# A change to a kernel

A Trainium2 kernel in raw Bass. Each change is traced through the code before it is run; then its result is given, and at the end why.

## The inputs

From the reference program:

~~~python
D_MODEL = 1024
BATCH = 1
SEQ = 256
DEPTH = 2
GRID_W = 64
CTX_LEN = 256
N_MIXERS = 4
Q_BLOCK = 128
ROPE_BASE = 10000.0
EPS = 1e-6
ADA_CHUNKS = 6
RET_HEADS = 4
RET_DK = D_MODEL // RET_HEADS
RET_DV = 2 * RET_DK
RET_CHUNK = 128
DIFF_HEADS = 8
DIFF_DH = D_MODEL // (2 * DIFF_HEADS)
DIFF_DV = 2 * DIFF_DH
NA_HEADS = 16
NA_DH = D_MODEL // NA_HEADS
NA_WIN_H = 8
NA_WIN_W = 16
MLA_HEADS = 16
MLA_Q_RANK = 256
MLA_KV_RANK = 128
MLA_NOPE = 64
MLA_ROPE = 32
MLA_V = 64
MLA_QK = MLA_NOPE + MLA_ROPE
FFN_HIDDEN = -(-8 * D_MODEL // (3 * 256)) * 256
CHUNK = 64
D_FF = 4096
LN_EPS = 1e-5
NORM_EPS = 1e-6
H_A = 4
DK_A = 128
DV_A = 128
CONV_K = 4
A_QK = H_A * DK_A
A_V = H_A * DV_A
H_B = 4
D_B = 128
B_PREV = 8
REL_CLIP = 128
B_W = H_B * D_B
H_C = 8
HKV_C = 2
G_C = H_C // HKV_C
D_C = 64
WINDOW = 128
C_PREV = WINDOW // CHUNK
C_Q = H_C * D_C
C_KV = HKV_C * D_C
N_BRANCH = 3
IN_SPLITS = (A_QK, A_QK, A_V, H_A, H_A, A_V, B_W, B_W, B_W, C_Q, C_KV, C_KV)
D_IN = sum(IN_SPLITS)
def setup_inputs(seed=0):
    out = dict(first_inputs(seed))
    for name, value in second_inputs(seed + 1).items():
        if name != "x":
            out[name + "_2"] = value
    return out
def setup_inputs(seed=0):
    import zlib
    import numpy as np
    out = dict(_drawn_inputs(seed))
    spreads = {}
    factors = {'ret_norm_g': 8.0,
     'diff_q_norm_g': 8.0,
     'diff_k_norm_g': 8.0,
     'diff_lambda': 8.0,
     'diff_subln_g': 25.116,
     'b_in_2': 8.0,
     'a_log_2': 4.779,
     'gdn_norm_g_2': 44.279,
     'rel_bias_2': 29.55,
     'sinks_2': 30.62,
     'b_gate_2': 8.0}
    for name, (base, spread) in spreads.items():
        noise = np.random.default_rng([zlib.crc32(name.encode()), seed]).standard_normal(out[name].shape)
        drawn = base * np.exp(spread * noise) if base else spread * noise
        out[name] = jnp.asarray(drawn.astype(out[name].dtype))
    for name, factor in factors.items():
        out[name] = (out[name] * factor).astype(out[name].dtype)
    return out
~~~

## The kernel

This version passes the check below. Parts that the changes do not touch are left out, as marked.

~~~python
import math
from contextlib import ExitStack
import numpy as np
import concourse.bass as bass
from concourse import mybir
F32 = mybir.dt.float32
F32R = mybir.dt.float32r
ALU = mybir.AluOpType
ACT = mybir.ActivationFunctionType
AX = mybir.AxisListType.X
P = 128
D = 1024
DC = D // P
T = 256
TT = 2 * T
CTX, LAT = slice(0, T), slice(T, TT)
# ... lines 17 to 19 left out
FFN_B = 22
FF_B = 32
LAMBDA_INIT = 0.8 - 0.6 * math.exp(-0.3)
ALPHA = 4.0 ** 0.25
LAYERS2 = 2
CH = 64
RAW, SPLIT = 4, 2
# ... lines 27 to 29 left out
FIRST = [("ada", ADA_FIRST, 0), ("ret_qkv", 16, 16), ("ret_g", 8, 8), ("ret_out", 8, 4), ("ffn_in0", 22, 22), ("ffn_out0", 11, 2),
         ("diff_in", 12, 20), ("diff_out", 4, 4), ("ffn_in1", 22, 22), ("ffn_out1", 11, 2)]
LAYER = [("ff1_in", 32, 32), ("ff1_out", 16, 4), ("w_in", 18, 18), ("w_gate", 12, 12), ("w_br", 6, 12),
# ... lines 33 to 37 left out
NORMS = 4 + 3 * LAYERS2
# ... lines 39 to 42 left out
    for name, tiles, groups in phases:
# ... lines 44 to 46 left out
PH = {**starts(FIRST, 0, 0), **starts(LAYER, N1, G1)}
# ... lines 48 to 55 left out
def build(nc, ws, xt, col1, row1, col2, row2, relb, cst, ret_cst, ret_dist, c64, crow, aw, lnrow, out):
    KB = 1024
    base = -(-nc.sbuf_base // 64) * 64
    def at(name, shape, kb, dtype=F32):
        return nc.alloc_sbuf_tensor_at(name, shape, dtype, offset=base + int(kb * KB) // 32 * 32)
# ... lines 61 to 63 left out
    X = at("X", [P, DC, TT], 48)
# ... lines 65 to 72 left out
    ident, ones, ones64, rot_ret, rot_diff, swap64 = (cs[:, i, :] for i in range(6))
# ... lines 74 to 86 left out
    AR = 106
# ... lines 88 to 90 left out
    SQ = at("SQ", [P, DC, TT], AR)
    SQ_RET = at("SQ_RET", [P, DC, TT], AR + 64)
    SQ_LAT = at("SQ_LAT", [P, DC, T], AR + 64)
    QK = at("QK", [P, 16, TT], AR)
    V = at("V", [P, RET_H, 4, TT], AR + 32)
    DM = at("DM", [P, RET_H, 4, T], AR + 64)
# ... lines 97 to 103 stand in the diff
    y_lo = at("y_lo", [P, 16, TT], AR, F32R)
    gs = at("gs", [P, 2, TT], AR + 84)
    gp = at("gp", [P, 2, TT], AR + 88)
    hid_hi = at("hid_hi", [P, FFN_B, TT], AR, F32R)
    hid_lo = at("hid_lo", [P, FFN_B, TT], AR + 44, F32R)
# ... lines 109 to 111 left out
    x_tok = at("x_tok", [P, 2, D], AR + 101.5)
    ln_rows = [at("ln1_rows", [P, 2, D], AR), at("ln2_rows", [P, 2, D], AR + 64)]
    rowsum = at("rowsum", [P, 2, 2], 103.65)
    negmu = at("negmu", [P, 2], 103.6875)
# ... lines 116 to 121 stand in the diff
    P1 = at("P1", [P, 2, TT], AR + 48)
# ... lines 123 to 184 left out
    with ExitStack() as ctx:
        ps = ctx.enter_context(nc.psum_tensor("ps", [P, 8, 512], F32))
        def sem(name):
            return ctx.enter_context(nc.semaphore(name))
        raw_full = [sem(f"raw_full{s}") for s in range(RAW)]
        (hi_done, lo_done, tile_used, sums_taken, mod_ready, tables_in, params_in, layer_used,
         x_in, silu_c_ready, operand_ready, silu_ready) = map(sem, (
            "hi_done", "lo_done", "tile_used", "sums_taken", "mod_ready", "tables_in", "params_in",
            "layer_used", "x_in", "silu_c_ready", "operand_ready", "silu_ready"))
        (sq_ready, square_sum, std_ready, scaled, normed, lgam_linear, lgam_curve,
# ... lines 195 to 203 stand in the diff
         so_std) = map(sem, (
            "lam_dot", "lam_exp", "qk_ready", "qk_sq", "qk_sums", "qk_sums_taken", "qk_std", "drot_ready", "drot_taken", "s_ready", "s_max", "s_exp", "s_prob", "s_turned", "s_copied", "so_ready",
            "so_taken", "so_sq", "so_sum", "so_var", "so_std"))
        (kswap_ready, kswap_taken, conv_silu, n_sq, n_sum, n_var, n_std,
         b_s, b_max, b_exp, b_prob, b_turned, b_copied, b_o, b_taken, bias_ready) = map(sem, (
# ... lines 209 to 218 left out
        waits_passed, ada_turned, cond_ready, cols_in, tables_ready, consts_in = map(sem, ("waits_passed", "ada_turned", "cond_ready", "cols_in", "tables_ready", "consts_in"))
        go_copied, block_ready = map(sem, ("go_copied", "block_ready"))
        (kc_in, za_in, conv_qk, conv_v, ba_in, ba_twice, gates_ready, k_taken, v_turned, v_taken) = map(sem, (
            "kc_in", "za_in", "conv_qk", "conv_v", "ba_in", "ba_twice", "gates_ready", "k_taken", "v_turned",
            "v_taken"))
        uu_ready = sem("uu_ready")
        half_done = sem("half_done")
        part_done, x_ready, hi_half, first_hi, sq_added = map(sem, (
            "part_done", "x_ready", "hi_half", "first_hi", "sq_added"))
        y_part, mu_ready, rstd_ready, z_ready, part_mu, s0_ready, z_turned, x_turned, x_copied, rows_in, m_ready = map(sem, (
# ... lines 229 to 234 stand in the diff
        d_ready = sem("d_ready")
        aT_full = [sem(f"aT_full{n}") for n in range(2)]
        aT_used, c_rows_in, c_rows_ready = map(sem, ("aT_used", "c_rows_in", "c_rows_ready"))
        (logit_in, dist_in, lam_in, band_in, mod_scaled, za_ready) = map(sem, (
            "logit_in", "dist_in", "lam_in", "band_in", "mod_scaled", "za_ready"))
        block = ctx.enter_context(nc.Block())
        def tiles(phase, layer, eng, body, first=0, count=None, per=4):
            n0, _, total = PH[phase]
            count = total - first if count is None else count
            turns = count // per
            done = 0
            if turns > 1:
                with eng.Fori(0, turns) as i:
                    for u in range(per):
                        body(i, u, n0 + first + u, i * (per // 4) + layer * (NL // 4))
# ... lines 250 to 261 stand in the diff
            return slice(T + q * P, T + q * P + P) if q < 2 else slice((q - 2) * P, (q - 1) * P)
        def group(phase, layer, g):
            return layer * GL + g + PH[phase][1]
        def raw_slot(s):
            return s % RAW
        def pair(phase, g):
            return 2 * ((PH[phase][1] + g) % 2)
        HALVES = [slice(0, 64), slice(64, P)]
        BESIDE_HEADS = [10] * 4 + [14] * 4 + [8] * 2
# ... lines 271 to 278 left out
        def _(sp):
            sp.dma_start(cols1[:], col1).then_inc(cols_in, 16)
            for n in range(RAW):
                sp.dma_start(raw[:, n], ws[n]).then_inc(raw_full[n], 16)
            sp.dma_start(X[:], xt).then_inc(x_in, 16)
            with sp.Fori(0, TILES // 4 - 1) as i:
                for u in range(4):
# ... lines 286 to 294 stand in the diff
            pool.dma_start(lgam[:], row1[:, 0:8]).then_inc(logit_in, 16)
            pool.wait_ge(tile_used, ADA_FIRST - 1 + SPLIT)
            pool.dma_start(c_rows[:], crow.rearrange("p (a b) -> p a b", b=D)).then_inc(c_rows_in, 16)
            pool.dma_start(dist[:], ret_dist).then_inc(dist_in, 16)
            pool.dma_start(rope_r[:], ret_cst).then_inc(tables_in, 16)
            pool.wait_ge(sums_taken, group("ffn_out0", 0, 2) + 2)
            pool.wait_ge(aT_used, len(ADA_HALVES))
            pool.dma_start(rope_d[:], cst[:, 768:1280].rearrange("p (a b) -> p a b", b=T)).then_inc(tables_in, 16)
            pool.dma_start(lamv[:], row1[:, 8:264].rearrange("p (a b) -> p a b", b=64)).then_inc(lam_in, 16)
            pool.wait_ge(sums_taken, group("ffn_out1", 0, 2) + 2)
# ... lines 305 to 310 left out
            for layer in range(LAYERS2):
# ... lines 312 to 322 left out
                pool.wait_ge(tile_used, layer * NL + PH["ff1_out"][0] + 5 + SPLIT)
                pool.dma_start(ln_rows[0][:], lnrow[bass.ds(layer * 2, 1)].rearrange("a p k c -> (a p) k c")
                               ).then_inc(rows_in, 16)
                pool.wait_ge(sc_v, layer * 4 + 4)
# ... lines 327 to 332 stand in the diff
            def pass_wait():
                pe.sem_inc(waits_passed)
            def product(out_, blk, s, rhs_hi, rhs_lo, start, stop):
                mm(out_, w_hi[:, s % SPLIT, blk], rhs_hi, start=start, stop=False)
                mm(out_, w_hi[:, s % SPLIT, blk], rhs_lo, start=False, stop=False)
                return mm(out_, w_lo[:, raw_slot(s), blk], rhs_hi, start=False, stop=stop)
# ... lines 339 to 342 left out
            def wait_tile(s, turn):
                pe.wait_ge(lo_done, turn * 4 + s + 1)
            def wide(phase, layer, rhs_hi, rhs_lo, width, first=0, count=None, ring=False, blocks=None, early=None):
# ... lines 346 to 348 left out
                def body(i, u, s, turn):
# ... lines 350 to 370 left out
            def wide_both(phase, layer, rhs, first=0, count=None, blocks=None):
                def body(i, u, s, turn):
                    wait_tile(s, turn)
                    pe.wait_ge(sums_taken, group(phase, layer, i * 4 + first + u - 1))
                    for n in range(2 * DC):
                        c, mi = (n // 2, n % 2) if blocks is not None else (n % DC, n // DC)
                        if blocks is not None and mi == 0:
                            pe.wait_ge(block_ready, blocks + c + 1)
                            pass_wait()
                        o, blk = ps[:, ring(first + u) + mi, :], mi * DC + c
                        mm(o.rearrange("p (a b) -> p a b", b=T), w_hi[:, s % SPLIT, blk], rhs[:, :, c, :], start=c == 0, stop=False)
                        ins = mm(o[:, 0:T], w_lo[:, raw_slot(s), blk], rhs[:, 0, c, :], start=False, stop=c == DC - 1)
                    ins.then_inc(tile_used, 1)
# ... lines 384 to 387 left out
            def values(phase, layer, x_hi, x_lo, nblk, first, count, after=None):
                def body(i, u, s, turn):
                    wait_tile(s, turn)
                    pe.wait_ge(sums_taken, group(phase, layer, i * 4 + first + u + (1 if nblk == 4 else -1)))
                    b = pair(phase, first + u) if nblk == 4 else bank(phase, first + u)
                    for kb in range(nblk):
                        o = ps[:, b + kb // 2, (kb % 2) * T:(kb % 2 + 1) * T].rearrange("p (a b) -> p a b", b=P)
                        for c in range(DC):
                            tok = slice(kb * P, kb * P + P)
                            ins = product_rows(o, slice(c, 16, DC), s, x_hi[:, c, tok], x_lo[:, c, tok],
                                               c == 0, c == DC - 1)
                    ins.then_inc(tile_used, 1)
                    if after is not None:
                        after(u)
                tiles(phase, layer, pe, body, first, count, per=4 if after is None else 16)
            def deep(phase, layer, rhs_hi, rhs_lo, width, parts, complete, early=None):
                def body(i, u, s, turn):
                    wait_tile(s, turn)
                    q = u % parts
                    if q == 0:
                        pe.wait_ge(sums_taken, group(phase, layer, u // parts + 1))
                    if u == parts - 1:
                        pe.wait_ge(operand_ready, complete)
                        pass_wait()
                    b = pair(phase, u // parts)
                    for mi in range(2):
                        if mi and early is not None:
                            early(u)
                        for c in range(DC):
                            ins = product(ps[:, b + mi, 0:width], mi * DC + c, s, rhs_hi[:, q * DC + c, :],
# ... lines 418 to 436 stand in the diff
                        for ci in range(2):
                            ins = product(ps[:, m, 0:width], ci * DC + m, s, hid_hi[:, 20 + ci, cols],
                                          hid_lo[:, 20 + ci, cols], False, ci == 1)
# ... lines 440 to 448 stand in the diff
                for c in some:
                    pe.wait_ge(sq_ready, q * DC + c + 1)
                    pass_wait()
                    ins = mm(ps[:, bank_, 0:width], ones, sq[:, c, 0:width], start=c == 0, stop=c == DC - 1)
                if c == DC - 1:
                    ins.then_inc(square_sum, 1)
            def added_squares(q, width, sq, number):
                pe.wait_ge(sq_added, number)
                pass_wait()
                mm(ps[:, 5, 0:width], ones, sq[:, 0, 0:width], start=True, stop=False)
            def rows_out(phase, layer, x_hi, x_lo, ready, low):
                total = PH[phase][2]
                def body(i, u, s, turn):
                    wait_tile(s, turn)
                    ready(u)
                    if u < total - 1:
                        order = [(ci, tb, cg) for ci in range(2) for tb in range(2) for cg in range(2)]
                    else:
                        order = [(ci, tb, cg) for tb in range(2) for cg in range(2) for ci in range(2)]
                    for ci, tb, cg in order:
                        tok = slice(tb * P, tb * P + P)
                        o = ps[:, low + tb + 2 * cg, :].rearrange("p (a b) -> p a b", b=P)
                        k = 2 * u + ci
                        ins = product_rows(o, slice(8 * ci + 4 * cg, 8 * ci + 4 * cg + 4), s, x_hi[:, k, tok], x_lo[:, k, tok],
                                           k == 0, k == 2 * total - 1)
                        if u == total - 1 and ci == 1 and (tb, cg) != (1, 1):
                            ins.then_inc(y_part, 1)
                    ins.then_inc(tile_used, 1)
                tiles(phase, layer, pe, body, per=16)
            def ff_out(phase, in_phase, layer, complete):
                def ready(u):
# ... lines 480 to 486 left out
            def turned_norm(n):
                pe.wait_ge(z_ready, n * 3 + 1)
                pass_wait()
                for c in range(DC):
                    nc.tensor.transpose(ps[:, 4 + 2 * (c % 2), (c // 2) * P:(c // 2 + 1) * P], x_tok[:, 0, c * P:c * P + P], ident)
                for c in (0, 2, 4, 6, 1, 3, 5, 7):
                    if c < 2:
                        pe.wait_ge(z_ready, n * 3 + 2 + c)
                        pass_wait()
                    ins = nc.tensor.transpose(ps[:, 5 + 2 * (c % 2), (c // 2) * P:(c // 2 + 1) * P], x_tok[:, 1, c * P:c * P + P],
                                              ident)
                    if c in (6, 7):
                        ins.then_inc(z_turned, 1)
# ... lines 500 to 537 left out
            ada_turn(ADA_FIRST - 1, 7)
            pe.wait_ge(mod_ready, ADA_FIRST)
# ... lines 540 to 557 stand in the diff
                        ins = mm(ps[:, 4 + kb // 2, (kb % 2) * T:(kb % 2 + 1) * T],
                                 QK[:, 8 + 2 * h + c, own * P:own * P + P], QK[:, 2 * h + c, cols],
                                 start=c == 0, stop=c == 1)
# ... lines 561 to 570 stand in the diff
            pe.wait_ge(sums_taken, group("ret_qkv", 0, 16) + 2)
            def head_turned(j):
                pe.wait_ge(ho_normed, j + 1)
                if j:
                    pe.wait_ge(ho_copied, j)
                for b in range(4):
                    ins = nc.tensor.transpose(ps[:, 2 if j < 12 else 7, b * P:b * P + P], nrm[:, j % 2, b * P:b * P + P], ident)
                ins.then_inc(ho_turned, 1)
# ... lines 579 to 594 left out
            pe.wait_ge(ho_copied, 12)
# ... lines 596 to 598 left out
            squares(1, slice(0, TT), range(6, DC), SQ_RET)
# ... lines 600 to 607 stand in the diff
                    w, k = u // 5, u % 5
                    s = PH["diff_in"][0] + 3 * w + (0, 1, 1, 2, 2)[k]
                    if k in (0, 1, 3):
                        wait_tile(s, 0)
                    pe.wait_ge(sums_taken, group("diff_in", 0, u) + 1)
                    b = u % 2
                    if u == 0:
                        for c in range(DC):
                            pe.wait_ge(block_ready, 2 * DC + c + 1)
# ... lines 617 to 800 left out
            squares(3, LAT, range(6, DC), SQ_LAT)
            wide_both("ffn_in1", 0, h_both[:, :, :, LAT], 0, 1, blocks=3 * DC)
# ... lines 803 to 810 stand in the diff
                    pass_wait()
                wide_both("ff1_in", layer, l_both, 0, 1, blocks=layer * 3 * DC + 4 * DC)
                for tb in range(2):
# ... lines 814 to 1081 left out
                turned_norm(layer * 3 + 1)
                wide_both("ff2_in", layer, l_both, 0, 1, blocks=layer * 3 * DC + 6 * DC)
                have(5)
# ... lines 1085 to 1091 stand in the diff
            def split_hi(s, turn):
                act.wait_ge(raw_full[raw_slot(s)], turn * 16 + 16 * (s // 4 + 1))
# ... lines 1094 to 1109 left out
            def squares(q, cols, some, sq):
                for c in some:
                    fn(sq[:, c, 0:cols.stop - cols.start], X[:, c, cols], ACT.Square).then_inc(sq_ready, 1)
# ... lines 1113 to 1120 left out
            def rms_root(q, width, bank_=5):
# ... lines 1122 to 1124 left out
                fn(rr[:, 0:width], rr[:, 0:width], ACT.Exp, scale=-0.5).then_inc(std_ready, 1)
# ... lines 1126 to 1128 left out
                return ps[:, 4 + 2 * (c % 2):6 + 2 * (c % 2), (c // 2) * P:(c // 2 + 1) * P]
# ... lines 1130 to 1136 stand in the diff
                act.drain()
                fn(inv_std[:, 0:1], inv_std[:, 0:1], ACT.Ln, scale=1.0 / D, bias=eps_col[:, 1:2])
                act.drain()
                fn(inv_std[:, 0:1], inv_std[:, 0:1], ACT.Exp, scale=-0.5).then_inc(rstd_ready, 1)
# ... lines 1141 to 1143 left out
                act.wait_ge(sums_taken, group(phase, layer, 4) + 2)
                fn(unused[:, 512:D], x_tok[:, 1, 512:D], ACT.Square, bias=lnt[:, 0:1], accum_out=lnt[:, 5:6])
                act.drain()
                act.wait_ge(mu_ready, n * 2 + 2)
# ... lines 1148 to 1153 stand in the diff
                    act.wait_ge(z_turned, n * 2 + 2)
                    fn(x_pair(c), turned_pair(c), ACT.Identity, scale=cols2[:, g + c:g + c + 1], bias=cols2[:, b + c:b + c + 1])
                    act.drain()
                def high(c):
                    if c % 2 == 0:
                        act.wait_ge(x_even, n * 3 + c // 2)
                    nc.scalar.copy(l_hi[:, c, :], X[:, c, LAT]).then_inc(normed, 1)
# ... lines 1161 to 1177 left out
            def swiglu(phase, layer, dst, width, number, first=0, count=None):
                def body(i, u, s, turn):
                    b = pair(phase, u)
                    act.wait_ge(tile_used, turn * 4 + s + 1 + SPLIT)
                    act.wait_ge(sums_taken, group(phase, layer, i * 4 + first + u + 1))
                    fn(dst[:, u % 2, 0:width], ps[:, b, 0:width], ACT.Silu).then_inc(silu_ready, 1)
                    split_hi(s + SPLIT, turn)
                    next_aT((FFN_IN_ADA + FFN_OUT_ADA)[u + 1])
                def body_both(i, u, s, turn):
                    b, own = ring(first + u), (first + u) % 2
# ... lines 1188 to 1244 left out
            def split_ada(phase, plan):
                def body(i, u, s, turn):
                    split_hi(s + SPLIT, turn)
# ... lines 1248 to 1253 stand in the diff
                if u == 1:
# ... lines 1255 to 1262 left out
            tiles("ret_qkv", 0, act, ret_decays, 0, 2 * RET_H, per=2 * RET_H)
            tiles("ret_qkv", 0, act, split_ada("ret_qkv", RET_QKV_ADA[8:] + [0]), 2 * RET_H, per=16)
            logs_and_exps()
            def head_copy(j):
                h, q = j // 4, j % 4
                act.wait_ge(ho_turned, j + 1)
                to = QK[:].rearrange("p (x y) t -> p x y t", x=2)[:, :, 2 * h:2 * h + 2, query_cols(q)]
# ... lines 1270 to 1293 left out
            last = PH["ret_out"][0] + 7 + SPLIT
# ... lines 1295 to 1304 left out
            tiles("ffn_out0", 0, act, split_ada("ffn_out0", FFN_OUT_ADA), 0, 10, per=16)
# ... lines 1306 to 1405 left out
            for layer in range(LAYERS2):
# ... lines 1407 to 1520 left out
                split_halves("w_out", layer)
                layer_norm(layer * 3 + 1, "w_out", layer, 1)
# ... lines 1523 to 1530 stand in the diff
                                 nc.vector.tensor_copy)
# ... lines 1532 to 1536 left out
            def ada_halves(many):
                for _ in range(many):
# ... lines 1539 to 1547 left out
                    if n % 16 == 15:
                        dve.drain()
                        some = mod[:, l, b - 15:b + 1, :]
# ... lines 1551 to 1556 left out
            def each(phase, layer, take, first=0, count=None, per=4, split_first=False, ada=None):
                def body(i, u, s, turn):
                    if split_first:
                        split_lo(s + SPLIT, turn)
                    dve.wait_ge(tile_used, turn * 4 + s + 1 + SPLIT)
                    take(i, u)
                    if not split_first:
                        split_lo(s + SPLIT, turn)
                    if ada is not None:
                        ada_halves(ada[u])
# ... lines 1567 to 1571 left out
            def next_lo(q, s, half, own=None, own_hi=None):
# ... lines 1573 to 1576 left out
                own, own_hi = (raw_slot(s), s % SPLIT) if own is None else (own, own_hi)
                some = slice(8 * half, 8 * half + 8)
# ... lines 1579 to 1584 left out
            def norm(q, cols, hi, lo, sq, then=None):
                width = cols.stop - cols.start
                dve.wait_ge(std_ready, q + 1)
                for c in range(DC + 2):
                    if c < DC:
                        tt(sq[:, c, 0:width], X[:, c, cols], rr[:, 0:width], ALU.mult).then_inc(scaled, 1)
# ... lines 1591 to 1593 left out
                copy(small[:, 15:16], small[:, 14:15]).then_inc(operand_ready, 1)
            def add_squares(q, width, sq):
                dve.wait_ge(sq_ready, q * DC + 6)
                tt(sq[:, 0:2, 0:width], sq[:, 0:2, 0:width], sq[:, 2:4, 0:width], ALU.add)
                dve.drain()
# ... lines 1599 to 1605 stand in the diff
                    stt(x, ps[:, (4 if phase == "w_out" else 0) + tb + 2 * cg, :], factor, x, ALU.mult, ALU.add, accum_out=rowsum[:, tb, cg:cg + 1]
                        ).then_inc(sums_taken, 1)
                def mean(tb):
                    dve.drain()
                    ts(negmu[:, tb:tb + 1], rowsum[:, tb, 0:1], rowsum[:, tb, 1:2], -1.0 / D, ALU.add, ALU.mult
# ... lines 1611 to 1620 stand in the diff
                dve.wait_ge(y_part, n * 3 + 3)
                add(1, 0)
                dve.drain()
                ts(lnt[:, 0:1], rowsum[:, 1, 0:1], -2.0 / D, None, ALU.mult).then_inc(part_mu, 1)
                dve.wait_ge(tile_used, turn * 4 + last + 1 + SPLIT)
# ... lines 1626 to 1633 stand in the diff
                ts(lnt[:, 2:3], lnt[:, 4:5], 1.0 / D, LN_EPS / ALPHA ** 2, ALU.mult, ALU.add)
                dve.drain()
# ... lines 1636 to 1641 stand in the diff
                    ts(z, z, negmu[:, 1:2], inv_std[:, 1:2], ALU.add, ALU.mult).then_inc(z_ready, 1)
# ... lines 1643 to 1680 left out
            def swiglu(phase, layer, gates, prods, hi, lo, width, number, ada=None, first=0, count=None, after=None):
                def take(i, u):
# ... lines 1683 to 1687 left out
                    blk = bass.ds(i * 4 + first + u, 1)
# ... lines 1689 to 1785 left out
            ts(rr[:, 0:8], small[:, 0:8], 1.0, None, ALU.add).then_inc(lgam_linear, 1)
# ... lines 1787 to 1794 left out
            dve.drain()
# ... lines 1796 to 1802 stand in the diff
                tt(expd[:, :, 2:4], expd[:, :, 2:4], dist[:, 2:4, 2:4], ALU.mult)
# ... lines 1804 to 1816 left out
            def rotate(x, sums, cos, sin, tmp):
                tt(tmp[:, 0], x, cos, ALU.mult)
# ... lines 1819 to 1825 stand in the diff
                    ALU.mult, ALU.mult)
                stt(att[:, h % 2, 4:6, :], ps[:, 6, :].rearrange("p (a c) -> p a c", c=T), 0.0625, DM[:, h, 2:4],
# ... lines 1828 to 1840 stand in the diff
                h, q = j // 4, j % 4
                if q == 2 and h < 3:
                    decays(h + 1)
                dve.wait_ge(ho_ready, j + 1)
# ... lines 1845 to 1847 left out
                nc.vector.bn_aggr(sx[:, 6:8], sx[:, 0:6]).then_inc(ho_var, 1)
                dve.wait_ge(ho_std, j + 1)
# ... lines 1850 to 1853 left out
            def take_g(i, u):
                dve.wait_ge(silu_ready, i * 4 + u + 1)
                for mi in range(2):
                    blk = i * 8 + 2 * u + mi
                    own = i * 4 + 2 * (u // 2) + 8 * (u % 2) + mi
# ... lines 1859 to 1881 left out
            last = PH["ret_out"][0] + 7
# ... lines 1883 to 1888 left out
            def ffn_out(phase, layer, number, parts, ada=None):
                each(phase, 0, lambda i, u: None, 0, 10, ada=ada)
                for m in range(DC):
                    if m < DC - 1:
                        dve.wait_ge(part_done, number * (DC - 1) + m + 1)
                    else:
                        dve.wait_ge(tile_used, PH[phase][0] + 11 + SPLIT)
                    add_gated(layer, 5, m, ps[:, m, :], parts).then_inc(x_ready, 1)
                    if number == 1 and 2 <= m < DC - 1:
                        first_lo(m - 2)
                dve.drain()
                copy(small[:, 15:16], small[:, 14:15]).then_inc(sums_taken, 2)
# ... lines 1901 to 2043 left out
            last = PH["diff_out"][0] + 3
# ... lines 2045 to 2051 left out
            def first_lo(c):
                dve.wait_ge(first_hi, c + 1)
                tt(l_lo[:, c, :], X[:, c, LAT], l_hi[:, c, :].bitcast(F32), ALU.subtract).then_inc(block_ready, 1)
# ... lines 2055 to 2058 left out
            dve.drain()
            copy(small[:, 15:16], small[:, 14:15]).then_inc(operand_ready, 1)
# ... lines 2061 to 2067 stand in the diff
                ff_out("ff1_out", 0, 0)
                def conv_step(st):
# ... lines 2070 to 2283 left out
                def part(t, g):
                    return t[:, 4 * g:4 * g + 4, :]
# ... lines 2286 to 2422 left out
    both = np.stack([a.reshape(8, P, -1, P), b.reshape(8, P, -1, P)], 0)
# ... lines 2424 to 2434 left out
def constants():
# ... lines 2436 to 2454 left out
    ang = pos * f[:, None]
# ... lines 2456 to 2461 left out
    cst = np.concatenate([ident, ones, ones64, partner(P), partner(32), swap, np.cos(ang), np.sin(ang),
# ... lines 2463 to 2469 stand in the diff
    fwd = np.where(ctx_key, T + t - l, np.maximum(t - j, 0))
    bwd = np.where(ctx_key, T - t + l, np.maximum(j - t, 0))
# ... lines 2472 to 2484 left out
def kernel(**inp):
# ... lines 2486 to 2529 left out
    for l in range(LAYERS2):
        bi = a["b_in_2"][l]
        fm = np.concatenate([bi[:1536], bi[1544:3080], bi[3592:4232]])
        col2.append(np.concatenate([columns(a[n][l]) for n in ("ln1_g_2", "ln1_b_2", "ln2_g_2", "ln2_b_2",
                                                               "ln3_g_2", "ln3_b_2")]
                                   + [columns(fm), columns(a["b_gate_2"][l]), columns(a["conv_w_2"][l]),
                                      columns(a["gdn_norm_g_2"][l]),
                                      columns(np.concatenate([bi[1536:1544], np.zeros(P - 8, f32)]))], 1))
        row2.append(np.concatenate([spread(v) for v in (bi[3080:3592], bi[4232:4360], bi[1536:1544],
                                                        a["a_log_2"][l], a["dt_bias_2"][l], a["sinks_2"][l])], 1))
        bias = a["rel_bias_2"][l][:, rel]
        relb.append(np.concatenate([bias[:, :P, :P], bias[:, P:]], 2).transpose(1, 0, 2))
# ... lines 2542 to 2548 stand in the diff
    arrays = {f"in_{k}": np.ascontiguousarray(v) for k, v in arrays.items()}
# ... lines 2550 to 2557 stand in the diff
~~~

## The check

Each version is built for the chip and then run in the instruction-level simulator with its race detector on. The run must end, and the outputs must be finite and agree with the reference within bounds. A version can fail by a data race, a semaphore race, a deadlock, NaN or inf, wrong values, a read of memory that it has not written, or a refusal by the build. The simulator fills memory that was never written with NaN and refuses most reads of bytes that still belong to an earlier tile.

## Change 1, to the kernel above

~~~diff
--- before.py
+++ after.py
@@ -97,7 +97,8 @@
     rope_r = at("rope_r", [P, 2, 2, T], AR + 80)
     dist = at("dist", [P, 4, 4, T], AR + 32)
     expd = at("expd", [P, 2, 4, T], AR + 48)
-    rtmp = at("rtmp", [P, 2, 2, T], AR + 84)
+    rtmp = at("rtmp", [P, 2, T], AR + 84)
+    partner_r = at("partner_r", [P, 2, 2, T], AR + 86)
     att = at("att", [P, 2, 6, T], AR + 84)
     nrm = at("nrm", [P, 2, TT], AR + 96)
     y_hi = at("y_hi", [P, 16, TT], AR + 32, F32R)
@@ -116,6 +117,8 @@
     inv_std = at("inv_std", [P, 2], 103.71875)
     lnt = at("lnt", [P, 8], 103.75)
     unused = at("unused", [P, D], 99, mybir.dt.bfloat16)
+    last_rows = at("last_rows", [P, 2, D], AR + 64)
+    y_tok = at("y_tok", [P, 2, D], AR + 72)
     QK1 = at("QK1", [P, 12, TT], AR)
     V1 = at("V1", [P, 4, D], AR + 24)
     E1 = at("E1", [P, 2, 2, TT], AR + 40)
@@ -195,9 +198,9 @@
          decays_exp, decays_ready, lgam_ready) = map(sem, (
             "sq_ready", "square_sum", "std_ready", "scaled", "normed",
             "lgam_linear", "lgam_curve", "decays_exp", "decays_ready", "lgam_ready"))
-        (rot_ready, rot_taken, att_ready, att_decayed, ho_ready, ho_var, ho_std, ho_normed, ho_turned, ho_copied,
+        (rot_ready, att_ready, att_decayed, ho_ready, ho_var, ho_std, ho_normed, ho_turned, ho_copied,
          ada_taken) = map(sem, (
-            "rot_ready", "rot_taken", "att_ready", "att_decayed", "ho_ready", "ho_var", "ho_std", "ho_normed",
+            "rot_ready", "att_ready", "att_decayed", "ho_ready", "ho_var", "ho_std", "ho_normed",
             "ho_turned", "ho_copied", "ada_taken"))
         (lam_dot, lam_exp, qk_ready, qk_sq, qk_sums, qk_sums_taken, qk_std, drot_ready, drot_taken,
          s_ready, s_max, s_exp, s_prob, s_turned, s_copied, so_ready, so_taken, so_sq, so_sum, so_var,
@@ -229,6 +232,7 @@
             "y_part", "mu_ready", "rstd_ready", "z_ready", "part_mu", "s0_ready", "z_turned", "x_turned", "x_copied", "rows_in",
             "m_ready"))
         x_even = sem("x_even")
+        y_ready = sem("y_ready")
         low_ready, halves_added = sem("low_ready"), sem("halves_added")
         shifted = sem("shifted")
         unit_done = sem("unit_done")
@@ -250,12 +254,13 @@
                 done = turns * per
             for u in range(done, count):
                 body(0, u, n0 + first + u, layer * (NL // 4))
-        RET_QKV_ADA = [0, 2, 1, 2, 1, 2, 1, 2, 1, 1, 1, 1, 1, 0, 0, 0]
+        RET_QKV_ADA = [0, 2, 1, 1, 1, 1, 1, 1, 2, 2, 2, 1, 1, 0, 0, 0]
         RET_G_ADA = [1] * 8
         RET_OUT_ADA = [1, 1, 1, 1, 2, 1, 1, 0]
         FFN_IN_ADA = [2, 1] * 11
         FFN_OUT_ADA = [2, 2, 2, 2, 2, 2, 2, 1, 0, 0, 0]
         HO_BANK = [0, 1, 3] * 4 + [4, 5, 6, 4]
+        OUT_PARTS = [(0, slice(0, D)), (1, slice(0, 512)), (1, slice(512, D))]
         def score_bank(r):
             return 4 if r < 13 else 4 + 2 * (r % 2)
         def query_cols(q):
@@ -286,9 +291,10 @@
                     sp.wait_ge(tile_used, i * 4 + u + 1 + SPLIT)
                     sp.dma_start(raw[:, u], ws[bass.ds(i * 4 + u + 4, 1)].rearrange("a p b c -> (a p) b c")
                                  ).then_inc(raw_full[u], 16)
-            sp.wait_ge(block_ready, DC * (NORMS + 1))
-            sp.dma_start(out, X[:, :, LAT]).then_inc(out_done, 16)
-            sp.wait_ge(out_done, 16)
+            for n, (tb, some) in enumerate(OUT_PARTS):
+                sp.wait_ge(y_ready, n + 1)
+                sp.dma_start(out[:, tb, some], y_tok[:, tb, some]).then_inc(out_done, 16)
+            sp.wait_ge(out_done, 16 * len(OUT_PARTS))
         @block.gpsimd
         def _(pool):
             pool.dma_start(cs[:], cst[:, 0:768].rearrange("p (a b) -> p a b", b=P)).then_inc(consts_in, 16)
@@ -327,6 +333,9 @@
                 pool.dma_start(ln_rows[1][:], lnrow[bass.ds(layer * 2 + 1, 1)].rearrange("a p k c -> (a p) k c")
                                ).then_inc(rows_in, 16)
                 pool.wait_ge(rows_in, layer * 32 + 32)
+            pool.wait_ge(sums_taken, group("ff2_in", LAYERS2 - 1, 5) + 2)
+            pool.dma_start(last_rows[:], lnrow[bass.ds(2 * LAYERS2, 1)].rearrange("a p k c -> (a p) k c")
+                           ).then_inc(rows_in, 16)
         @block.tensor
         def _(pe):
             mm = nc.tensor.matmul
@@ -418,19 +427,31 @@
                                           rhs_lo[:, q * DC + c, :], q == 0 and c == 0, q == parts - 1 and c == DC - 1)
                     ins.then_inc(tile_used, 1)
                 tiles(phase, layer, pe, body, per=4 * parts)
-            def ffn_out(phase, cols, number, after=None):
+            def ffn_out(phase, cols, ready, after=None):
                 width = cols.stop - cols.start
+                s0 = PH[phase][0]
+                def part(t, blocks):
+                    for ci in range(2):
+                        for m in blocks:
+                            ins = product(ps[:, m, 0:width], ci * DC + m, s0 + t, hid_hi[:, 2 * t + ci, cols],
+                                          hid_lo[:, 2 * t + ci, cols], t == 0 and ci == 0, False)
+                    return ins
+                pe.wait_ge(sums_taken, group(phase, 0, 0))
+                for t in range(2):
+                    wait_tile(s0 + t, 0)
+                    part(t, range(4, DC))
                 pe.wait_ge(sums_taken, group(phase, 0, 2))
-                def body(first):
-                    def run(i, u, s, turn):
-                        wait_tile(s, turn)
-                        for ci in range(2):
-                            blk = bass.ds(i * 8 + 2 * (u + first) + ci, 1)
-                            for m in range(DC):
-                                ins = product(ps[:, m, 0:width], ci * DC + m, s, hid_hi[:, blk, cols], hid_lo[:, blk, cols],
-                                              first == 0 and ci == 0, False)
-                        ins.then_inc(tile_used, 1)
-                    return run
+                for t in range(2):
+                    part(t, range(4)).then_inc(tile_used, 1)
+                pe.wait_ge(operand_ready, ready)
+                def body(i, u, s, turn):
+                    wait_tile(s, turn)
+                    for ci in range(2):
+                        blk = bass.ds(i * 8 + 2 * (u + 2) + ci, 1)
+                        for m in range(DC):
+                            ins = product(ps[:, m, 0:width], ci * DC + m, s, hid_hi[:, blk, cols], hid_lo[:, blk, cols],
+                                          False, False)
+                    ins.then_inc(tile_used, 1)
                 def last(i, u, s, turn):
                     wait_tile(s, turn)
                     for m in range(DC):
@@ -440,9 +461,7 @@
                         ins.then_inc(part_done if m < DC - 1 else tile_used, 1)
                         if after is not None and m >= 3:
                             after(m - 3)
-                tiles(phase, 0, pe, body(0), 0, 1)
-                tiles(phase, 0, pe, body(1), 1, 8)
-                tiles(phase, 0, pe, body(9), 9, 1)
+                tiles(phase, 0, pe, body, 2, 8)
                 tiles(phase, 0, pe, last, 10, 1)
             def squares(q, cols, some, sq, bank_=5):
                 width = cols.stop - cols.start
@@ -540,18 +559,11 @@
             wide("ret_qkv", 0, h_hi, h_lo, TT, 0, 4, blocks=0)
             pe.wait_ge(operand_ready, 1)
             wide("ret_qkv", 0, h_hi, h_lo, TT, 4, 4)
-            def rotated(r):
-                if r == 0:
-                    pe.wait_ge(sums_taken, group("ret_qkv", 0, 8) + 2)
-                if r >= 4:
-                    pe.wait_ge(rot_taken, r - 3)
-                mm(ps[:, 4 + r % 4, :].rearrange("p (a b) -> p a b", b=T), rot_ret, QK[:, 2 * r:2 * r + 2, LAT],
-                   start=True, stop=True).then_inc(rot_ready, 1)
             def ret_scores(h, part):
                 if part == 0 and h:
                     pe.wait_ge(att_decayed, h)
                 elif part == 0:
-                    pe.wait_ge(rot_taken, 8)
+                    pe.wait_ge(sums_taken, group("ret_qkv", 0, 8) + 2)
                 for kb in range(3 * part, 3 * part + 3):
                     own, cols = (kb, LAT) if kb < 4 else (kb - 4, CTX)
                     for c in range(2):
@@ -561,10 +573,7 @@
                 if part:
                     ins.then_inc(att_ready, 1)
             def beside_value(u):
-                if u < 4:
-                    rotated(2 * u)
-                    rotated(2 * u + 1)
-                elif u == 5:
+                if u == 5:
                     ret_scores(0, 0)
                     ret_scores(0, 1)
             values("ret_qkv", 0, h_hi, h_lo, 4, 8, 8, after=beside_value)
@@ -600,8 +609,7 @@
             wide("ffn_in0", 0, h_hi, h_lo, TT, 0, 4, blocks=DC)
             pe.wait_ge(operand_ready, 3)
             wide("ffn_in0", 0, h_hi, h_lo, TT, 4)
-            pe.wait_ge(operand_ready, 4)
-            ffn_out("ffn_out0", slice(0, TT), 0, lambda c: squares(2, slice(0, TT), [c], SQ, 0))
+            ffn_out("ffn_out0", slice(0, TT), 4, lambda c: squares(2, slice(0, TT), [c], SQ, 0))
             squares(2, slice(0, TT), range(5, DC), SQ, 0)
             def projection():
                 for u in range(20):
@@ -803,8 +811,7 @@
             pe.wait_ge(operand_ready, 7)
             wide_both("ffn_in1", 0, h_both[:, :, :, LAT], 1, 1)
             wide_both("ffn_in1", 0, h_both[:, :, :, LAT], 2)
-            pe.wait_ge(operand_ready, 8)
-            ffn_out("ffn_out1", slice(0, T), 1)
+            ffn_out("ffn_out1", slice(0, T), 8)
             for layer in range(LAYERS2):
                 def have(k):
                     pe.wait_ge(operand_ready, layer * 7 + 9 + k)
@@ -1085,7 +1092,8 @@
                 wide_both("ff2_in", layer, l_both, 1, 3)
                 wide_both("ff2_in", layer, l_both, 4)
                 ff_out("ff2_out", "ff2_in", layer, layer * 7 + 15)
-                turned_norm(layer * 3 + 2)
+                if layer < LAYERS2 - 1:
+                    turned_norm(layer * 3 + 2)
         @block.scalar
         def _(act):
             fn = nc.scalar.activation
@@ -1130,7 +1138,7 @@
             def split_halves(phase, layer):
                 for half in range(2):
                     next_hi(0, PH[phase][0] + PH[phase][2] - 2 + SPLIT, layer * (NL // 4), half)
-            def layer_norm(n, phase, layer, j):
+            def layer_norm(n, phase, layer, j, final=False):
                 s, turn = PH[phase][0] + PH[phase][2] - 1 + SPLIT, layer * (NL // 4)
                 act.wait_ge(mu_ready, n * 2 + 1)
                 fn(unused[:], x_tok[:, 0], ACT.Square, bias=negmu[:, 0:1], accum_out=inv_std[:, 0:1])
@@ -1148,6 +1156,8 @@
                 fn(inv_std[:, 1:2], lnt[:, 5:6], ACT.Ln, scale=1.0 / D, bias=lnt[:, 6:7])
                 act.drain()
                 fn(inv_std[:, 1:2], inv_std[:, 1:2], ACT.Exp, scale=-0.5).then_inc(rstd_ready, 1)
+                if final:
+                    return
                 next_hi(0, s, turn, 0)
                 g, b = C_LN[j]
                 def full(c):
@@ -1248,6 +1258,11 @@
                     next_aT(plan[u + 1])
                 return body
             def ret_decays(i, u, s, turn):
+                act.wait_ge(tile_used, s + 1 + SPLIT)
+                b = pair("ret_qkv", u)
+                for to, own in (HALVES, HALVES[::-1]):
+                    ins = nc.scalar.copy(partner_r[to, u % 2], ps[own, b:b + 2, T:TT])
+                ins.then_inc(rot_ready, 1)
                 split_hi(s + SPLIT, turn)
                 next_aT(RET_QKV_ADA[u + 1] if u else 0)
                 h = u // 2
@@ -1523,8 +1538,9 @@
                 swiglu("ff2_in", layer, None, T, 84)
                 logs_and_exps()
                 only_split("ff2_out", layer, 0, 14, per=16)
-                split_halves("ff2_out", layer)
-                layer_norm(layer * 3 + 2, "ff2_out", layer, 2)
+                if layer < LAYERS2 - 1:
+                    split_halves("ff2_out", layer)
+                layer_norm(layer * 3 + 2, "ff2_out", layer, 2, layer == LAYERS2 - 1)
         @block.vector
         def _(dve):
             tt, ts, stt, copy = (nc.vector.tensor_tensor, nc.vector.tensor_scalar, nc.vector.scalar_tensor_tensor,
@@ -1599,7 +1615,7 @@
                 tt(sq[:, 0:2, 0:width], sq[:, 0:2, 0:width], sq[:, 4:6, 0:width], ALU.add)
                 dve.drain()
                 tt(sq[:, 0, 0:width], sq[:, 0, 0:width], sq[:, 1, 0:width], ALU.add).then_inc(sq_added, 1)
-            def layer_norm(n, phase, layer, j, factor):
+            def layer_norm(n, phase, layer, j, factor, final=False):
                 last, turn = PH[phase][0] + PH[phase][2] - 1, layer * (NL // 4)
                 def add(tb, cg):
                     x = x_tok[:, tb, cg * 512:cg * 512 + 512]
@@ -1611,10 +1627,12 @@
                        ).then_inc(mu_ready, 1)
                 def weights_lo(s, count, half):
                     next_lo(3 + 2 * n + count, s + turn * 4, half, raw_slot(s), s % SPLIT)
-                weights_lo(last + 1, 1, 0)
+                if not final:
+                    weights_lo(last + 1, 1, 0)
                 dve.wait_ge(y_part, n * 3 + 1)
                 add(0, 0)
-                weights_lo(last + 1, 1, 1)
+                if not final:
+                    weights_lo(last + 1, 1, 1)
                 dve.wait_ge(y_part, n * 3 + 2)
                 add(0, 1)
                 mean(0)
@@ -1626,8 +1644,11 @@
                 add(1, 1)
                 dve.drain()
                 ts(negmu[:, 1:2], rowsum[:, 1, 0:1], rowsum[:, 1, 1:2], -1.0 / D, ALU.add, ALU.mult)
-                dve.wait_ge(rstd_ready, n * 2 + 1)
-                ts(x_tok[:, 0], x_tok[:, 0], negmu[:, 0:1], inv_std[:, 0:1], ALU.add, ALU.mult).then_inc(z_ready, 1)
+                if final:
+                    stt(y_tok[:, 0], x_tok[:, 0], negmu[:, 0:1], last_rows[:, 0], ALU.add, ALU.mult)
+                else:
+                    dve.wait_ge(rstd_ready, n * 2 + 1)
+                    ts(x_tok[:, 0], x_tok[:, 0], negmu[:, 0:1], inv_std[:, 0:1], ALU.add, ALU.mult).then_inc(z_ready, 1)
                 dve.drain()
                 tt(lnt[:, 1:2], negmu[:, 1:2], lnt[:, 0:1], ALU.subtract)
                 dve.wait_ge(s0_ready, n + 1)
@@ -1636,6 +1657,16 @@
                 stt(lnt[:, 3:4], lnt[:, 1:2], -1.0, lnt[:, 1:2], ALU.mult, ALU.mult)
                 dve.drain()
                 tt(lnt[:, 6:7], lnt[:, 2:3], lnt[:, 3:4], ALU.add).then_inc(mu_ready, 1)
+                if final:
+                    dve.wait_ge(rstd_ready, n * 2 + 1)
+                    stt(y_tok[:, 0], y_tok[:, 0], inv_std[:, 0:1], last_rows[:, 1], ALU.mult, ALU.add).then_inc(y_ready, 1)
+                    stt(y_tok[:, 1], x_tok[:, 1], negmu[:, 1:2], last_rows[:, 0], ALU.add, ALU.mult)
+                    dve.drain()
+                    dve.wait_ge(rstd_ready, n * 2 + 2)
+                    for tb, some in OUT_PARTS[1:]:
+                        stt(y_tok[:, tb, some], y_tok[:, tb, some], inv_std[:, 1:2], last_rows[:, 1, some], ALU.mult, ALU.add
+                            ).then_inc(y_ready, 1)
+                    return
                 dve.wait_ge(rstd_ready, n * 2 + 2)
                 for odd in range(2):
                     z = x_tok[:, 1].rearrange("p (a b c) -> p a b c", b=2, c=P)[:, :, odd, :]
@@ -1796,7 +1827,16 @@
             stt(lgam[:], lgam[:], 0.0, small[:, 8:16], ALU.min, ALU.subtract).then_inc(lgam_ready, 1)
             def take_qk(i, u):
                 b = pair("ret_qkv", u)
-                copy(QK[:, bass.ds(i * 8 + 2 * u, 2), :], ps[:, b:b + 2, :]).then_inc(sums_taken, 1)
+                copy(QK[:, 2 * u:2 * u + 2, :], ps[:, b:b + 2, :])
+                if u == 0:
+                    dve.wait_ge(tables_in, 16)
+                dve.wait_ge(rot_ready, u + 1)
+                x, other = QK[:, 2 * u:2 * u + 2, LAT], partner_r[:, u % 2]
+                tt(other, other, rope_r[:, 1], ALU.mult)
+                dve.drain()
+                tt(rtmp[:], x, rope_r[:, 0], ALU.mult)
+                dve.drain()
+                tt(x, rtmp[:], other, ALU.add).then_inc(sums_taken, 1)
             def make_decays(h):
                 dve.wait_ge(dist_in, 16)
                 dve.wait_ge(decays_exp, 2 * h + 2)
@@ -1819,7 +1859,6 @@
                 tt(tmp[:, 1], sums, sin, ALU.mult)
                 dve.drain()
                 return tt(x, tmp[:, 0], tmp[:, 1], ALU.add)
-            dve.wait_ge(tables_in, 16)
             def decays(h):
                 dve.wait_ge(att_ready, h + 1)
                 stt(att[:, h % 2, 0:4, :], ps[:, 4:6, :].rearrange("p b (a c) -> p (b a) c", c=T), 0.0625, DM[:, h],
@@ -1828,13 +1867,7 @@
                     ALU.mult, ALU.mult).then_inc(att_decayed, 1)
             def take_v_rotate(i, u):
                 take_v(i, u)
-                if u < 4:
-                    for r in (2 * u, 2 * u + 1):
-                        dve.wait_ge(rot_ready, r + 1)
-                        rotate(QK[:, 2 * r:2 * r + 2, LAT], ps[:, 4 + r % 4, :].rearrange("p (a b) -> p a b", b=T),
-                               rope_r[:, 0], rope_r[:, 1], rtmp).then_inc(rot_taken, 1)
-                        dve.drain()
-                elif u == 6:
+                if u == 6:
                     decays(0)
             each("ret_qkv", 0, take_v_rotate, 8, 8, ada=RET_QKV_ADA[8:])
             for j in range(16):
@@ -2061,7 +2094,10 @@
             for layer in range(LAYERS2):
                 def ff_out(phase, n, j):
                     tiles(phase, layer, dve, lambda i, u, s, turn: split_lo(s + SPLIT, turn), 0, 14, per=16)
-                    layer_norm(layer * 3 + n, phase, layer, j, 0.5 / ALPHA)
+                    final = layer * 3 + n == LAYERS2 * 3 - 1
+                    if final:
+                        dve.wait_ge(rows_in, LAYERS2 * 32 + 16)
+                    layer_norm(layer * 3 + n, phase, layer, j, 0.5 / ALPHA, final)
                 swiglu("ff1_in", layer, None, None, fh_hi, fh_lo, T, 52)
                 dve.wait_ge(x_copied, layer + 1)
                 dve.wait_ge(params_in, layer * 48 + 48)
@@ -2463,7 +2499,8 @@
                           rows(bandB), rows(bandC)], 1).astype(np.float32)
     f = 10000.0 ** -((i % 64) / 64.0)
     ang = np.stack([row[None] * f[:, None], col[None] * f[:, None]], 1)
-    rope = np.stack([np.cos(ang), np.sin(ang)], 1).astype(np.float32)
+    sign = np.where(i < 64, -1.0, 1.0)[:, None, None]
+    rope = np.stack([np.cos(ang), np.sin(ang) * sign], 1).astype(np.float32)
     j = np.concatenate([np.arange(T) - T, np.arange(T)]).reshape(4, P).T[:, :, None]
     ctx_key = (j < 0)
     l = j + T
@@ -2542,7 +2579,7 @@
     aw = np.stack([a["ada_w"][l].T.reshape(48, P, D)[b] for l, b in ADA_HALVES])
     crow = np.concatenate([spread(a["c_ctx"]), spread(a["c"])], 1)
     lnrow = np.stack([np.stack([spread(a[f"ln{k}_g_2"][l]), spread(a[f"ln{k}_b_2"][l])], 1)
-                      for l in range(LAYERS2) for k in (1, 2)])
+                      for l, k in [(l, k) for l in range(LAYERS2) for k in (1, 2)] + [(LAYERS2 - 1, 3)]])
     cst, rope, dist, c64 = constants()
     arrays = dict(ws=ws, xt=xt, col1=col1, row1=row1, col2=np.stack(col2), row2=np.stack(row2),
                   relb=np.stack(relb), cst=cst, ret_cst=rope, ret_dist=dist, c64=c64, crow=crow, aw=aw, lnrow=lnrow)
@@ -2550,8 +2587,8 @@
     nc = bacc.Bacc("TRN2", target_bir_lowering=False, num_devices=1, dynamic_dma_scratch_size=8192)
     args = [nc.dram_tensor(k, v.shape, mybir.dt.from_np(v.dtype), kind="ExternalInput").ap()
             for k, v in arrays.items()]
-    args.append(nc.dram_tensor("out_0", (P, DC, T), F32, kind="ExternalOutput").ap())
+    args.append(nc.dram_tensor("out_0", (P, 2, D), F32, kind="ExternalOutput").ap())
     build(nc, *args)
     r = run_bass_kernel_spmd(nc, [arrays], core_ids=[0])
     got = r.results[0]["out_0"]
-    return got.transpose(1, 0, 2).reshape(D, T).T[None]
+    return got.transpose(1, 0, 2).reshape(T, D)[None]
~~~

### Trace

1. The hunks, in order:
   - `rtmp` shrinks to 2 KiB at AR+84. `partner_r` (4 KiB) lies at AR+86. `last_rows` and `y_tok` (8 KiB each) lie at AR+64 and AR+72.
   - `rot_taken` goes and `y_ready` comes. `RET_QKV_ADA` and `OUT_PARTS` change.
   - SP stores `y_tok` in three DMAs. Pool loads `last_rows`.
   - PE `ffn_out` starts tiles 0 and 1 on banks 4-7 early. The PE rotation products are removed, and so is the last `turned_norm`.
   - ACT gains half-swapping copies from PSUM and a `final` exit. DVE gains the matching `final` path and rotates inside `take_qk`.
   - The host signs the sine, adds a fifth `lnrow` and reshapes the output.

2. Layout. `rope_r` is AR+80..84, `rtmp` 84..86, `partner_r` 86..90 and `att` 84..96. Only `att` overlaps the temporaries. Its first write is in `decays(0)`, on DVE, after all eight rotations and after `att_ready`. PE issues those scores only after `sums_taken` shows eight q/k groups. The overlap is in order.

3. ADA counts. The old first eight sum to 11 and the rest to 5. The new ones sum to 8 and 8. Both total 16, and ACT and DVE read the same list. `FFN_OUT_ADA` already has runs of 2. This closes.

4. Do the partner copies see the right tile? For u=0, ACT waits `tile_used >= s+1+SPLIT`, as `each` does, then copies `ps[64:128, b:b+2, 256:512]` to partitions 0-63 and the other half to 64-127. Both sides are [64,2,256] and start at 0 or 64. A ScalarE read of PSUM and write of SBUF is allowed. `rot_ready` rises on the second copy. DVE waits for u+1 before reading either half.

5. Can slot u%2 be overwritten early? Group(k)+2 means k groups taken. PE pairs alternate, so tile u=2 may write the pair of u=0 only after that group was taken. `sums_taken` now rises on the last add, which reads the multiplied partner. ACT's u=2 copy waits for PE's tile 2, so it follows. The same holds for u=7 after u=5. PE cannot overwrite ACT's source either, since DVE passes `rot_ready` before incrementing. The wait inside `wide` is left out, but the alternating pair requires that bound.

6. Can this form a cycle? PE finishes tile u, ACT copies, DVE rotates and PE takes tile u+2. ACT copies before its split and decay work, so DVE's `rot_ready` wait needs no later DVE action of that trip. `tables_in` comes from Pool after a tile count already passed. No cycle appears.

7. DVE hazards. The QK copy is separated from the read of `x` by the other multiply and a drain. `rtmp` is drained before the add. The next trip's drain precedes its rewrite. The index changes from `i*8+2*u` to `2*u`. The q/k `each` call is left out, but ACT's partner body runs with `per=2*RET_H` = 8, so it has i=0 and u to 7. A like DVE call makes the indices equal.

8. PSUM reads. `copy(QK[...], ps[:, b:b+2, :])` waits only for `tile_used`. ACT's copies from the same two banks wait for the same value. Does anything order them? No. The PSUM page of the Trainium skill says ScalarE and VectorE reads of one bank and quadrant collide on the chip, reads against reads included. No bytes are written by either, so a detector of conflicting accesses has no read-write pair here. Whether this simulator also flags two reads is not shown. This stays an open risk.

9. Rotation values. The result is x·cos + swapped·sin, with the first 64 rows signed -1. That is the rotate-half form the removed product needs. The `partner` helper is left out. Its half swap agrees with the angle index `i % 64`.

10. `ffn_out` banks. `group(phase,0,0)` means 20 of 22 input groups are taken. In `ffn_in0`, pairs use banks 0-3 only. In `ffn_in1`, the ring wait permits four pairs. With `ring` (left out) cycling pairs from bank 0, groups 18 and 19 hold banks 4-7 and groups 20 and 21 hold banks 0-3. Banks 4-7 are free at that count, and `group(phase,0,2)` then frees banks 0-3.

11. `ffn_out` operands. Tiles 0 and 1 read hidden blocks 0..3, produced by DVE's groups 0 to 3, long before group 20. Each bank starts once, at t=0, ci=0. Both weight tiles stay in the two split slots until their second halves increment `tile_used`. Their splits follow input tiles 20 and 21, already issued, so `wait_tile` can pass. The loop reads blocks 4..19: i=0,u=0 gives 4,5 and i=1,u=3 gives 18,19. `last` takes 20,21. All eleven tiles increment the count once.

12. Final rows. `rows_in` reaches 64 in the Pool loop. The new DMA makes 80, equal to DVE's `LAYERS2*32+16`. The DMA lies over `ln_rows[1]`, and starts after five groups of layer 1's `ff2_in` are taken. The old rows' readers are left out. No printed line reads them so late.

13. Final norm, n=5. Means and negmu are drained before use. DVE subtracts and multiplies by the gain row, waits `rstd_ready >= 11`, then scales and adds the bias. The second block waits for 12. Several drains separate the first `y_tok` write from its read. ACT still performs both root calculations before returning. The skipped splits are for tile 16 and beyond of `ff2_out`. The loop of 14 already split tiles up to 15, so PE lacks nothing. `turned_norm` is skipped with its readers.

14. Output. `y_ready` reaches 3, each store covering exactly the part finished. SP waits for 48, the full sum. Token index is tb*128+p, and `transpose(1,0,2).reshape(T,D)` gives that. The fifth `lnrow` is index 4, ln3 of layer 1.

15. Weighing. Reuse of slots, counts, early banks and final rows close on printed lines or their implied bounds. The riskiest new access is ACT's `partner_r` copy. Its data is closed by `dve.wait_ge(rot_ready, u + 1)` and by the later `sums_taken`. The unordered pair of reads in one bank remains, and would show as a bank conflict if the check counts reads. The forecast leans to a pass, with that conflict as the chief doubt.

Verdict before the run: it passes the check (chance of passing: 64 in 100).

### Result

The version failed with a data race.

~~~text
PsumBankConflict: PSUM bank conflict (core 0): DVE READ(ps) and the earlier Activation READ(ps) both use PSUM bank 0, partitions 0-31, and nothing orders them: the earlier instruction is Activation instruction #45 and engine DVE is only synchronized with Activation instructions through #43.
Prior Instruction I-13542 : ACT TensorCopy out=[dt.float32@partner_r_86_set+65536:[[1024, 64], [1, 512]]] in=[dt.float32@ps_set+256:[[4096, 64], [512, 2], [1, 256]]]  update:S[rot_ready]++1
Current Instruction I-15977 : DVE TensorCopy wait:S[tile_used]>=11 out=[dt.float32@QK_79_set:[[8192, 128], [1, 1024]]] in=[dt.float32@ps_set:[[4096, 128], [1, 1024]]] 
~~~

## Trying a fix

Step 8 found this: `take_qk`'s copy, held only by `tile_used>=11`, meets ACT's second partner copy (#45, `rot_ready`) in bank 0, partitions 0-31; DVE is synchronized only through #43. The existing `rot_ready` wait must precede DVE's copy; no other unordered PSUM read pair appears in the printed change.

~~~diff
--- before.py
+++ after.py
@@ -1828,8 +1828,8 @@
             def take_qk(i, u):
                 b = pair("ret_qkv", u)
-                copy(QK[:, 2 * u:2 * u + 2, :], ps[:, b:b + 2, :])
                 if u == 0:
                     dve.wait_ge(tables_in, 16)
                 dve.wait_ge(rot_ready, u + 1)
+                copy(QK[:, 2 * u:2 * u + 2, :], ps[:, b:b + 2, :])
                 x, other = QK[:, 2 * u:2 * u + 2, LAT], partner_r[:, u % 2]
                 tt(other, other, rope_r[:, 1], ALU.mult)
~~~

The copy now follows both ACT reads of its tile. ACT may read the next tile meanwhile, but in the other pair of banks. ACT copies before its split, so the earlier wait adds no cycle, and the existing drain still separates the copy from the read of `x`. No count or space changes. The remaining doubt is a second fault hidden so far, in the early banks of `ffn_out` or the final rows; a pass is more likely. Chance of passing: 74 in 100.

The patched version passed the check.

The run confirms that placing `dve.wait_ge(rot_ready, u + 1)` before the copy cures the fault, and that the early banks and final rows pass this check; the patched version was not run on a chip. No hunk was tested alone. DVE's copy can no longer overlap ACT's partner copies of the same tile; the rest of the change stays.

## Why change 1 failed

The deciding rule is in the PSUM page of the Trainium skill: ScalarE and VectorE may not access one bank and 32-partition quadrant at once, even when both only read. On a chip it reports `PSUM_COLLISION` and mostly wrong data for such overlapping reads (this kernel on a chip: not run). Before change 1, the printed lines of `ret_decays` had no PSUM copy to meet DVE's read.

The trace in hindsight. Step 8 found the exact pair, answered that nothing orders it, and cited the rule, but kept it only as an open risk, arguing that "a detector of conflicting accesses has no read-write pair here". That argument looks at byte conflicts alone, while the cited page counts reads against reads. The open risk should have been the finding. The call that hands `take_qk` to `each` is left out, so the printed lines alone do not rule out an order made there; the message shows that none was.

Step 4 was true for `partner_r` only: the wait guards its bytes, not the shared bank. Step 15 likewise closed only the data of that access and kept the pair of reads as a doubt; its lean to a pass was the error. Step 2 was also wrong that only `att` overlaps the temporaries: by the printed offsets `gs`, `gp` and `hid_lo` overlap them too, though the failure did not come from that.

The recounted sums in step 3 (11 and 5, then 8 and 8) and step 12 (64 + 16 = 80) hold. Step 10's use of `ring` stays an inference, though the patched version passed with those early banks in place.

To carry over. When a change lets a second engine read or write a PSUM bank and quadrant that another engine also reads or writes, look for an order that puts one access after the other has completed, even where both only read; a shared wait on the producer does not order the two readers.
